# A change to a kernel

A Trainium2 kernel in Tile for eight cores. Each change is traced through the code before it is run; then its result is given, and at the end why.

## The inputs

From the reference program:

~~~python
D_MODEL = 1024
BATCH = 1
SEQ = 1024
DEPTH = 2
D_MIX = D_MODEL
N_MIXERS = 4
D_GROUP = D_MIX // N_MIXERS
MLA_HEADS = 4
MLA_Q_RANK = D_MODEL // 4
MLA_KV_RANK = D_MODEL // 8
MLA_NOPE = 64
MLA_ROPE = 32
MLA_V = D_GROUP // MLA_HEADS
ROPE_THETA = 10000.0
CONV_WIDTH = 3
CONV_CH = D_GROUP
POOL_WINDOWS = (2, 4, 8, 16)
POOL_GROUPS = len(POOL_WINDOWS)
POOL_CH = D_GROUP // POOL_GROUPS
SWA_HEADS = 4
SWA_KV_HEADS = 2
SWA_HEAD_DIM = D_GROUP // SWA_HEADS
SWA_WINDOW = 128
BLOCK = 128
D_FF = -(-8 * D_MODEL // (3 * 256)) * 256
RMS_EPS = 1e-6
IN_SPLITS = (MLA_Q_RANK, MLA_KV_RANK, MLA_ROPE,
             CONV_CH, CONV_CH, CONV_CH,
             D_GROUP,
             SWA_HEADS * SWA_HEAD_DIM,
             SWA_KV_HEADS * SWA_HEAD_DIM,
             SWA_KV_HEADS * SWA_HEAD_DIM)
D_IN = sum(IN_SPLITS)
kernel_name = "hybrid_parallel_mla_conv_pool_swa"
_drawn_inputs = setup_float32
def setup_float32(seed: int = 0) -> dict:
    key = jax.random.key(0)
    ks = jax.random.split(key, 17)
    f32 = jnp.float32
    def dense(k, shape, fan_in):
        return jax.random.normal(k, shape, f32) * fan_in ** -0.5
    def gain(k, shape):
        return 1.0 + 0.05 * jax.random.normal(k, shape, f32)
    return {
        "x": jax.random.normal(ks[0], (BATCH, SEQ, D_MODEL), f32),
        "attn_norm": gain(ks[1], (DEPTH, D_MODEL)),
        "w_in": dense(ks[2], (DEPTH, D_MODEL, D_IN), D_MODEL),
        "mla_q_norm": gain(ks[3], (DEPTH, MLA_Q_RANK)),
        "w_uq": dense(ks[4], (DEPTH, MLA_Q_RANK, MLA_HEADS * (MLA_NOPE + MLA_ROPE)), MLA_Q_RANK),
        "mla_kv_norm": gain(ks[5], (DEPTH, MLA_KV_RANK)),
        "w_ukv": dense(ks[6], (DEPTH, MLA_KV_RANK, MLA_HEADS * (MLA_NOPE + MLA_V)), MLA_KV_RANK),
        "conv_w": dense(ks[7], (DEPTH, CONV_WIDTH, CONV_CH), CONV_WIDTH),
        "pool_w": dense(ks[8], (DEPTH, POOL_GROUPS, POOL_CH, POOL_CH), POOL_CH),
        "pool_scale": gain(ks[9], (DEPTH, D_GROUP)),
        "swa_sinks": 0.5 * jax.random.normal(ks[10], (DEPTH, SWA_HEADS), f32),
        "mix_norm": gain(ks[11], (DEPTH, D_MIX)),
        "w_o": dense(ks[12], (DEPTH, D_MIX, D_MODEL), D_MIX),
        "ffn_norm": gain(ks[13], (DEPTH, D_MODEL)),
        "w_gate_up": dense(ks[14], (DEPTH, D_MODEL, 2 * D_FF), D_MODEL),
        "w_down": dense(ks[15], (DEPTH, D_FF, D_MODEL), D_FF),
        "final_norm": gain(ks[16], (D_MODEL,)),
    }
def setup_float32(seed=0):
    import zlib
    import numpy as np
    out = dict(_drawn_inputs(seed))
    spreads = {}
    factors = {'mla_q_norm': 2.682}
    for name, (base, spread) in spreads.items():
        noise = np.random.default_rng([zlib.crc32(name.encode()), seed]).standard_normal(out[name].shape)
        drawn = base * np.exp(spread * noise) if base else spread * noise
        out[name] = __import__('jax').numpy.asarray(drawn.astype(out[name].dtype))
    for name, factor in factors.items():
        out[name] = (out[name] * factor).astype(out[name].dtype)
    return out
def setup_inputs():
    return {k: jnp.asarray(v).astype(jnp.bfloat16) for k, v in setup_float32(0).items()}
~~~

## The kernel

This version passes the check below. Parts that the changes do not touch are left out, as marked.

~~~python
import math
from contextlib import ExitStack, contextmanager
import ml_dtypes
import numpy as np
import concourse.bass as bass
import concourse.replica_groups as rg
import concourse.tile as tile
from concourse import mybir
F32 = mybir.dt.float32
BF16 = mybir.dt.bfloat16
ALU = mybir.AluOpType
ACTF = mybir.ActivationFunctionType
# ... lines 13 to 16 left out
L, S, D, DIN, DFF = 2, 1024, 1024, 1952, 2816
# ... lines 18 to 23 left out
HALVES = [(0, 512), (512, 1024)]
PIECES = [(0, 512), (512, 768), (768, 1024)]
CHUNKS = [[0, 1, 2], [3, 4, 5], [6, 7, 8], [9, 10]]
HW = 516
# ... lines 28 to 34 left out
def _tables():
# ... lines 36 to 42 left out
    st = np.tile(toks.T, (4, 1)).reshape(128, 8, 128).transpose(1, 0, 2)
# ... lines 44 to 52 left out
    bias = np.zeros((8, 128, 4, 256), np.float32)
    for b in range(8):
        ok = (dist >= 0) & (dist < 128) & (b * 128 + k >= 0)
        for h in range(4):
            sl = 2.0 ** (-8.0 * (h + 1) / 4)
            bias[b, :, h] = np.where(ok, -sl * dist, NEG)
    band = np.zeros((8, 128, 2, 4, 128), np.float32)
    t = np.arange(128)[None, :]
    for b in range(8):
        for half in range(2):
            src = (np.arange(128) - (128 if half == 0 else 0))[:, None]
# ... lines 64 to 73 left out
def _route(arm, r, me=None):
    base = arm.logical - arm.logical % 8
    src = rg.logical_to_physical_core_id(arm.logical if me is None else base + me, 0)
    dst = rg.logical_to_physical_core_id(base + r, 0)
    to = rg.CoreAddress.from_physical(dst)
# ... lines 79 to 83 left out
def kernel(tc: tile.TileContext, ins: dict, outs: list) -> None:
# ... lines 85 to 87 left out
    t_mask = nc.inline_tensor(mask_np, name="t_mask")
# ... lines 89 to 93 left out
    V, A, P, T, SP = nc.vector, nc.scalar, nc.gpsimd, nc.tensor, nc.sync
    w_in, w_o, wgu, wd = ins["w_in"], ins["w_o"], ins["w_gate_up"], ins["w_down"]
    with ExitStack() as es:
        const = es.enter_context(tc.tile_pool(name="const", bufs=1))
        wpool = es.enter_context(tc.tile_pool(name="wpool", bufs=1))
        fpool = es.enter_context(tc.tile_pool(name="fpool", bufs=1))
        act = es.enter_context(tc.tile_pool(name="act", bufs=1))
        act2 = es.enter_context(tc.tile_pool(name="act2", bufs=2))
        small = es.enter_context(tc.tile_pool(name="small", bufs=4))
        ps = es.enter_context(tc.tile_pool(name="ps", bufs=2, space=bass.MemoryType.PSUM))
# ... lines 104 to 119 left out
            b = wpool.tile([128, 8, 768], BF16, name="wb")
            c = wpool.tile([128, 8, 768], BF16, name="wc", tag="wc")
# ... lines 122 to 129 left out
            w = wpool.tile([128, 8, D], BF16, name="wo", tag="wc")
# ... lines 131 to 151 left out
        wuq, wukv = [], []
        def load_up(l):
# ... lines 154 to 156 left out
            t = const.tile([128, 512], BF16, name="wukv")
            SP.dma_start(out=t[:], in_=ins["w_ukv"][l])
            wukv.append(t)
        def load_poolw(l, eng):
            for g in range(4):
                lo = (g % 2) * 64
                eng.dma_start(out=poolz[lo:lo + 64, g // 2, lo:lo + 64], in_=ins["pool_w"][l, g])
        x_bf = act.tile([128, D], BF16, name="x_bf", tag="rec0")
        SP.dma_start(out=x_bf[:], in_=ins["x"][0, :, :])
        eye = const.tile([128, 128], BF16, name="eye")
        SP.dma_start(out=eye[:], in_=t_eye[:, :])
        grow = const.tile([32, 128], BF16, name="grow")
# ... lines 169 to 171 left out
        tf = const.tile([128, 321], F32, name="tf")
        P.dma_start(out=tf[:], in_=t_f32[bass.ds(pid, 1), :, :].rearrange("o p f -> (o p) f"))
# ... lines 174 to 176 left out
        gq = const.tile([128, L, 256], BF16, name="gq")
        gkv = const.tile([128, L, 128], BF16, name="gkv")
        P.dma_start(out=gkv[:], in_=ins["mla_kv_norm"][:, :].partition_broadcast(128))
        P.dma_start(out=gq[:], in_=ins["mla_q_norm"][:, :].partition_broadcast(128))
        poolz = const.tile([128, 2, 128], BF16, name="poolz")
        V.memset(poolz[:], 0.0)
        load_up(0)
        rows = const.tile([32, 128], BF16, name="rows")
        P.dma_start(out=rows[0:12, :], in_=ins["conv_w"][:, :, :].rearrange("l w (t c) -> (l w t) c", c=128))
        P.dma_start(out=rows[12:16, :], in_=ins["pool_scale"][:, :].rearrange("l (t c) -> (l t) c", c=128))
        P.dma_start(out=rows[16:32, :], in_=ins["mix_norm"][:, :].rearrange("l (t c) -> (l t) c", c=128))
        maskt = const.tile([128, S], BF16, name="maskt")
        biast = const.tile([128, 4, 256], BF16, name="biast")
        band = const.tile([128, 2, 4, 128], BF16, name="band")
        wb, wc = load_mix(0, lambda: bulk(maskt[:], t_mask[bass.ds(pid, 1), :, :].rearrange("o p f -> (o p) f")))
        bulk(band[:], t_band[bass.ds(pid, 1), :, :].rearrange("o p (s g t) -> (o p) s g t", s=2, g=4))
# ... lines 193 to 198 stand in the diff
        ones = const.tile([128, 128], BF16, name="ones")
        V.memset(ones[:], 1.0)
        neghalf = const.tile([128, 1], F32, name="neghalf")
        V.memset(neghalf[:], -0.5)
        qrz = const.tile([128, 4, 128], BF16, name="qrz")
        qsz = const.tile([128, 4, 128], BF16, name="qsz")
        wukT = const.tile([128, 4, 128], BF16, name="wukT")
        for t in (qrz, qsz, wukT):
            V.memset(t[:], 0.0)
        par = const.tile([128, 32], F32, name="par")
        x = const.tile([128, D], F32, name="x")
        eyef = const.tile([128, 128], F32, name="eyef")
        wqr = const.tile([128, 2, 2, 128], BF16, name="wqr")
        cdiag = const.tile([128, 3, 2, 128], BF16, name="cdiag")
        def prep_qr(l):
            src = wuq[l][:].rearrange("p k (h e) -> p k h e", h=4)
            for k in range(2):
                d0 = wqr[:, k, 0, :].rearrange("p (h e) -> p h e", h=4)
                d1 = wqr[:, k, 1, :].rearrange("p (h e) -> p h e", h=4)
                P.tensor_copy(d0[:], src[:, k, :, 64:96])
                P.tensor_copy(d1[:, :, 0:16], src[:, k, :, 80:96])
                P.tensor_copy(d1[:, :, 16:32], src[:, k, :, 64:80])
        def prep_uk(l):
            pt = ps.tile([128, 2, 128], BF16, name="pt", tag="t")
            for h in range(4):
                b = (h % 2) * 64
                T.transpose(pt[b:b + 64, h // 2, :], wukv[l][:, h * 128:h * 128 + 64], eye[:])
            for h in range(4):
                b = (h % 2) * 64
                A.copy(wukT[b:b + 64, h, :], pt[b:b + 64, h // 2, :])
        def prep_conv(l):
            for w in range(3):
                for i in range(2):
                    c = l * 6 + w * 2 + i
                    P.tensor_scalar(cdiag[:, w, i, :], eye[:], par[:, c:c + 1], None, ALU.mult)
        def rstd_of(ssq, n):
            t = small.tile([128, 1], F32, name="rs_t")
            V.tensor_scalar(t[:], ssq, 1.0 / n, EPS, ALU.mult, ALU.add)
            r = small.tile([128, 1], F32, name="rs_r")
            P.tensor_tensor(r[:], t[:], neghalf[:], ALU.pow)
            return r
        def square(src, lo, hi):
            junk = act.tile([128, 512], BF16, name="junk")
            ssq = small.tile([128, 1], F32, name="ssq")
            A.activation(junk[:, 0:hi - lo], src[:, lo:hi], ACTF.Square, accum_out=ssq[:])
            return ssq
        def rms_finish(ss):
            v = small.tile([128, 1], F32, name="rs_v0")
            V.tensor_scalar(v[:], ss[0][:], 1.0 / D, EPS, ALU.mult, ALU.add)
            for i, q in enumerate(ss[1:]):
                w = small.tile([128, 1], F32, name=f"rs_v{i + 1}")
                V.scalar_tensor_tensor(w[:], q[:], 1.0 / D, v[:], ALU.mult, ALU.add)
                v = w
            r = small.tile([128, 1], F32, name="rs_r")
            P.tensor_tensor(r[:], v[:], neghalf[:], ALU.pow)
            return r, v
        def raw_T(accs, pieces, g, ready):
            xb = act.tile([128, D], BF16, name="h", tag="h")
            xT = act.tile([128, 8, 128], BF16, name="hT")
            ss, pts = [], []
            n = len(pieces)
            def evac(i):
                lo, hi = pieces[i]
                k = (hi - lo) // 128
                gc = gcol[:, g + lo // 128:g + hi // 128].unsqueeze(2).to_broadcast([128, k, 128])
                V.tensor_tensor(xT[:, lo // 128:hi // 128, :], pts[i][:, 0:k, :], gc, ALU.mult)
            def trans(i):
                lo, hi = pieces[i]
                pt = ps.tile([128, 4, 128], BF16, name="pt", tag="t")
                for k in range((hi - lo) // 128):
                    T.transpose(pt[:, k, :], xb[:, lo + k * 128:lo + (k + 1) * 128], eye[:])
# ... lines 270 to 285 stand in the diff
            if n == 2:
                evac(0)
            else:
                evac(1)
            trans(n - 1)
            evac(n - 1)
            def x_add():
                for i in range(n - 2 if n == 2 else 1, n):
                    lo, hi = pieces[i]
                    V.tensor_tensor(x[:, lo:hi], accs[i], x[:, lo:hi], ALU.add)
            return xT, ss, x_add
        def row_of(r):
            rw = act2.tile([128, 128], F32, name="rw")
            A.activation(rw[:], ones[:], ACTF.Copy, scale=r[:])
            pr = ps.tile([128, 128], F32, name="prr", tag="t")
            T.matmul(pr[:], rw[:], eyef[:], start=True, stop=True)
# ... lines 302 to 310 stand in the diff
            r, _ = rms_finish(ss)
            h = act.tile([128, D], BF16, name="h", tag="h")
            hT = act.tile([128, 8, 128], BF16, name="hT")
            V.tensor_scalar(h[:, 0:512], src[:, 0:512], r[:], None, ALU.mult)
            A.activation(h[:, 512:1024], src[:, 512:1024], ACTF.Copy, scale=r[:])
            for i in range(2):
                pt = ps.tile([128, 4, 128], BF16, name="pt", tag="t")
                for k in range(4):
                    T.transpose(pt[:, k, :], h[:, i * 512 + k * 128:i * 512 + (k + 1) * 128], eye[:])
                gc = gcol[:, g + i * 4:g + i * 4 + 4].unsqueeze(2).to_broadcast([128, 4, 128])
                V.tensor_tensor(hT[:, i * 4:i * 4 + 4, :], pt[:], gc, ALU.mult)
            return hT
# ... lines 323 to 326 left out
        def send_to(cc, dst, src, to, eight=False):
            (recv,) = cc.sems
            for arm in tc.SwitchCoreId([POOL], n=128):
                pnc, rid, m = _route(arm, to(arm.logical % 8))
                cc.remote_dma(dst, src, remote_sem=recv, pid=pnc, routing_id=rid, dma_engine_mask=_eight(m) if eight else m)
            cc.wait_inc(recv, 8 if eight else 16, acquire=[dst])
        sc = 1.0 / math.sqrt(96.0)
        gcol = const.tile([128, 32], F32, name="gcol")
        pp = ps.tile([128, 128], BF16, name="pt", tag="t")
        T.transpose(pp[:, 0:32], grow[:], eye[0:32, 0:32])
        ss = [square(x_bf, 0, 512), square(x_bf, 512, 1024)]
        A.copy(gcol[:], pp[:, 0:32])
        for l in range(L):
            def col(gi, t):
                c = 16 + l * 8 + gi * 2 + t
                return par[:, c:c + 1]
            def proj(dst, w, c0):
                for k in range(8):
                    T.matmul(dst, w[:, k, c0:c0 + 128], hT[:, k, :], start=(k == 0), stop=(k == 7))
            every = act.tile([128, 8, 384], BF16, name="every")
            with remote(every[:]) as cc:
                if l == 0:
                    hT = norm_T(x_bf, ss, 0)
                    prep_qr(0)
                else:
                    hT = xT
                    rx, vx = rms_finish(ss)
                    ev = small.tile([128, 1], F32, name="ev")
                    V.tensor_scalar(ev[:], vx[:], EPS, None, ALU.mult)
                pkv = ps.tile([128, 160], F32, name="pkv", tag="s")
                for k in range(8):
                    T.matmul(pkv[:], hT[:, k, :], wa[:, k, 256:416], start=(k == 0), stop=(k == 7))
                pcq = ps.tile([128, 256], F32, name="psb", tag="s")
                for k in range(8):
                    T.matmul(pcq[:], hT[:, k, :], wa[:, k, 0:256], start=(k == 0), stop=(k == 7))
                mine = act2.tile([128, 384], BF16, name="mine")
                junk = act.tile([128, 256], BF16, name="junk2")
                ssq = small.tile([128, 1], F32, name="ssq")
                A.activation(junk[:, 0:128], pkv[:, 0:128], ACTF.Square, accum_out=ssq[:])
                def rstd_c(q, n):
                    if l == 0:
                        return rstd_of(q, n)
                    t = small.tile([128, 1], F32, name="rs_t")
                    V.scalar_tensor_tensor(t[:], q, 1.0 / n, ev[:], ALU.mult, ALU.add)
                    r = small.tile([128, 1], F32, name="rs_r")
                    P.tensor_tensor(r[:], t[:], neghalf[:], ALU.pow)
                    return r
                r = rstd_c(ssq[:], 128)
                k1 = small.tile([128, 32], F32, name="k1")
                k2 = small.tile([128, 32], F32, name="k2")
                for o, i0, tab in ((k1[:], 128, tokC), (k2[:, 0:16], 144, tokS[:, 0:16]), (k2[:, 16:32], 128, tokS[:, 16:32])):
                    src = pkv[:, i0:i0 + tab.shape[1]]
                    if l == 0:
                        V.tensor_tensor(o, src, tab, ALU.mult)
                    else:
                        V.scalar_tensor_tensor(o, src, rx[:], tab, ALU.mult, ALU.mult)
                V.scalar_tensor_tensor(mine[:, 128:256], pkv[:, 0:128], r[:], gkv[:, l, :], ALU.mult, ALU.mult)
                krn = act.tile([128, 4, 32], BF16, name="krn")
                V.tensor_tensor(krn[:], k1[:].unsqueeze(1).to_broadcast([128, 4, 32]), k2[:].unsqueeze(1).to_broadcast([128, 4, 32]), ALU.add)
                ssq = small.tile([128, 1], F32, name="ssq")
                A.activation(junk[:], pcq[:], ACTF.Square, accum_out=ssq[:])
                ptc = ps.tile([128, 128], BF16, name="pt", tag="t")
# ... lines 389 to 404 stand in the diff
            rq = rstd_c(ssq[:], 256)
            if l == 0:
                pp = ps.tile([128, 128], BF16, name="pt", tag="t")
                T.transpose(pp[:, 0:32], rows[:], eye[0:32, 0:32])
                A.copy(par[:], pp[:, 0:32])
                prep_uk(0)
            cqn = act.tile([128, 256], BF16, name="cqn")
            V.scalar_tensor_tensor(cqn[:], pcq[:], rq[:], gq[:, l, :], ALU.mult, ALU.mult)
            if l == 0:
                prep_conv(0)
                P.tensor_copy(eyef[:], eye[:])
                P.tensor_copy(x[:], x_bf[:])
            mine2 = act2.tile([128, HW], BF16, name="mine2")
            st = {}
            def p_kv():
                pv = ps.tile([128, 256], F32, name="pg", tag="g")
                proj(pv[:, 0:128], wb, 256)
                for k in range(8):
                    T.matmul(pv[:, 128:256], hT[:, k, :], wb[:, k, 384:512], start=(k == 0), stop=(k == 7))
                A.copy(mine2[:, 0:256], pv[:])
            def p_two(name, w, c0):
                t = ps.tile([128, 2, 128], F32, name="pg", tag="g")
                proj(t[:, 0, :], w, c0)
                proj(t[:, 1, :], w, c0 + 128)
                st[name] = t
            ucs = act.tile([128, 2, 128], F32, name="ucs")
            zx = act2.tile([128, 2, 130], BF16, name="zx")
            def p_up():
                pup = ps.tile([128, 256], F32, name="pu", tag="g")
                for k in range(8):
                    T.matmul(pup[:], hT[:, k, :], wc[:, k, 512:768], start=(k == 0), stop=(k == 7))
                st["up"] = pup
# ... lines 437 to 451 stand in the diff
                b = (h % 2) * 64
                for k in range(2):
                    T.matmul(pqn[b:b + 64, h // 2, :], wuq[l][:, k, h * 96:h * 96 + 64], cqT[:, k, :], start=(k == 0), stop=(k == 1))
            for m in range(2):
                for k in range(2):
                    T.matmul(pqr[:, m, :], wqr[:, k, m, :], cqT[:, k, :], start=(k == 0), stop=(k == 1))
            qn = act.tile([128, 2, 128], BF16, name="qn")
            A.copy(qn[:], pqn[:])
            q1 = act.tile([128, 128], F32, name="q1")
            q2 = act.tile([128, 128], F32, name="q2")
# ... lines 462 to 468 stand in the diff
            for h in range(4):
                sl = slice(h * 32, (h + 1) * 32)
                V.tensor_tensor(qrz[sl, h, :], q1[sl, :], q2[sl, :], ALU.add)
            qlT = act.tile([128, 4, 128], BF16, name="qlT")
# ... lines 473 to 478 stand in the diff
            def scores(h):
                s = ps.tile([128, 1024], F32, name="psb", tag="s")
                for j in range(2):
                    T.matmul(s[:, j * 512:(j + 1) * 512], qlT[:, h, :], every[:, 4 * j:4 * j + 4, 0:128], start=True, stop=False)
                    T.matmul(s[:, j * 512:(j + 1) * 512], qrz[:, h, :], every[:, 4 * j:4 * j + 4, 256:384], start=False, stop=True)
                st["s", h] = s
            def smax(h):
                sm = act2.tile([128, 1024], F32, name="sm", tag="sm")
                mx = small.tile([128, 1], F32, name="mx")
                V.tensor_tensor_reduce(sm[:], st["s", h][:], maskt[:], 1.0, -3e38, ALU.add, ALU.max, mx[:])
                nm = small.tile([128, 1], F32, name="nm")
                V.tensor_scalar(nm[:], mx[:], -sc, None, ALU.mult)
                st["m", h] = sm, nm
            def sexp(h):
                sm, nm = st["m", h]
                pr = act2.tile([128, 1024], BF16, name="pr", tag="pr")
                A.activation(pr[:], sm[:], ACTF.Exp, bias=nm[:], scale=sc, accum_out=sumA[:, h:h + 1])
                st["p", h] = pr
            def ptrans(h):
                pr = st["p", h]
                pt = ps.tile([128, 8, 128], BF16, name="pt", tag="t")
                for j in range(8):
                    T.transpose(pt[:, j, :], pr[:, j * 128:(j + 1) * 128], eye[:])
                st["t", h] = pt
            def pcopy(h):
                V.tensor_copy(PT[:, :, h, :], st["t", h][:])
            def square_ch(y, gi):
                ysq = act2.tile([128, 2, 128], BF16, name="ysq")
                P.tensor_tensor(ysq[:], y[:], y[:], ALU.mult)
                st["q", gi] = y, ysq
            def ssq_ch(gi):
                y, ysq = st["q", gi]
# ... lines 511 to 519 stand in the diff
                pss = ps.tile([128, 128], F32, name="pss", tag="t")
                T.matmul(pss[:], rw[:], eyef[:], start=True, stop=True)
                ys = act.tile([128, 2, 128], BF16, name=f"ys{gi}")
                for t in range(2):
                    V.scalar_tensor_tensor(ys[:, t, :], y[:, t, :], col(gi, t), pss[:], ALU.mult, ALU.mult)
                st["y", gi] = ys
            def qs_evac():
                pq2 = st["qs"]
                for h in range(4):
                    b, kb = (h % 2) * 64, (h // 2) * 64
                    A.activation(qsz[kb:kb + 64, h, :], pq2[b:b + 64, h // 2, :], ACTF.Copy, scale=0.125)
            def halo_send():
                A.copy(mine2[:, 260:516], st["up"][:])
                send_to(cc, hal[:], mine2[:], lambda r: (r + 1) % 8, eight=True)
                live.close()
            scores(0)
            smax(0)
            scores(1)
            sexp(0)
            smax(1)
            if l == 1:
                p_up()
                wo = load_wo(1)
                for c in (2, 3):
                    load_gu(1, c)
                    load_dn(1, c)
                halo_send()
                scores(2)
                sexp(1)
# ... lines 549 to 557 stand in the diff
                sexp(1)
                A.copy(ucs[:], st["uc"][:])
                smax(2)
                p_two("gc", wc, 0)
                z_make()
                ptrans(0)
                p_up()
                wo = load_wo(0)
                load_dn(0, 0)
                for c in (1, 2, 3):
                    load_gu(0, c)
                    load_dn(0, c)
                sexp(2)
                halo_send()
                pcopy(0)
                scores(3)
            hP = act.tile([128, 8, 128], BF16, name="hP")
# ... lines 575 to 595 stand in the diff
                T.matmul(sw[:], eye[:], biast[:, 2 * p:2 * p + 2, :], start=True, stop=False)
                for i in range(2):
                    h = 2 * p + i
# ... lines 599 to 620 stand in the diff
            for t in range(2):
                T.matmul(pm[:, t, :], poolz[:, t, :], pb[:, t, :], start=True, stop=True)
            yc = act.tile([128, 2, 128], BF16, name="yc")
# ... lines 624 to 635 stand in the diff
                for j in range(8):
# ... lines 637 to 675 stand in the diff
                for j, vv in enumerate((hal, mine2)):
                    T.matmul(pd[:, h, :], spT[:, j, h, :], vv[:, 128 + b:192 + b], start=(j == 0), stop=(j == 1))
# ... lines 678 to 700 stand in the diff
            ydT = act.tile([128, 2, 128], BF16, name="ys3")
# ... lines 702 to 711 stand in the diff
            xT, ss, x_add = raw_T(accs, HALVES, 16 + l * 8, out_proj_3)
            rx, _ = rms_finish(ss)
            x_add()
            fgu, fdn = dict(gus), dict(dns)
            aa = act.tile([128, 2, NFT, 128], BF16, name="aa", tag="PT")
            aT = [aa[:, s] for s in range(2)]
            def gate_up(c, s, mid=None):
                n = len(CHUNKS[c])
                src = xT if s == 0 else hP
                pg = ps.tile([128, 3, 128], F32, name="pg", tag="g")
                pu = ps.tile([128, 3, 128], F32, name="pu", tag="t")
                for u, dst in ((0, pg), (1, pu)):
                    for i in range(n):
                        for k in range(8):
                            T.matmul(dst[:, i, :], fgu[c][:, k, u, i * 128:(i + 1) * 128], src[:, k, :], start=(k == 0), stop=(k == 7))
                    if u == 0 and mid is not None:
                        mid()
                g, u = pg, pu
                if s == 0:
                    rb = st["rr"][:].unsqueeze(1).to_broadcast([128, n, 128])
                    g = act2.tile([128, 3, 128], F32, name="gs", tag="sm")
                    V.tensor_tensor(g[:, 0:n], pg[:, 0:n], rb, ALU.mult)
                    u = act2.tile([128, 3, 128], F32, name="us", tag="sm")
                th = act2.tile([128, 3, 128], F32, name="th", tag="pr")
                A.activation(th[:, 0:n], g[:, 0:n], ACTF.Tanh, scale=0.5)
                if s == 0:
                    V.tensor_tensor(u[:, 0:n], pu[:, 0:n], rb, ALU.mult)
                V.scalar_tensor_tensor(th[:, 0:n], th[:, 0:n], 1.0, g[:, 0:n], ALU.add, ALU.mult)
                f0 = CHUNKS[c][0]
                V.scalar_tensor_tensor(aT[s][:, f0:f0 + n, :], th[:, 0:n], 0.5, u[:, 0:n], ALU.mult, ALU.mult)
            def send_h():
                st["rr"] = row_of(rx)
                hn = normed(xT, st["rr"])
# ... lines 745 to 747 left out
            depth[0] = 2
            if l == 0:
                wa = load_wa(1)
                load_up(1)
                wb, wc = load_mix(1, lambda: None)
                load_poolw(1, SP)
                SP.dma_start(out=fing[:], in_=ins["final_norm"][:].partition_broadcast(128))
# ... lines 755 to 762 stand in the diff
                for j in range(2):
                    down(accP[j][:], 1, cs, j * 512, (j + 1) * 512)
            rec = act.tile([128, D], BF16, name="rec")
            with remote(rec[:], ring=True) as cc:
                gate_up(1, 0)
                gate_up(0, 1)
                gate_up(1, 1)
                if l == 1:
                    fall = wpool.tile([128, 8, D], BF16, name="fall", tag="wc")
                    P.memset(fall[:, 1:8, :], 0.0)
                accP = [ps.tile([128, 512], F32, name="psb", tag="s") for _ in range(2)]
# ... lines 774 to 784 left out
                for j in range(2):
                    down(accP[j][:], 1, [2, 3], j * 512, (j + 1) * 512)
                    (A.copy if j == 0 else V.tensor_copy)(snd[:, j * 512:(j + 1) * 512], accP[j][:])
                send_to(cc, rec[:], snd[:], lambda r: r ^ 1)
            if l == L - 1:
                last = ExitStack()
                fin = last.enter_context(tc.collective(replica_groups=GROUPS, shared_outs=[fall[:]], sems=2, alternate_barrier_sems=True))
# ... lines 792 to 800 stand in the diff
            ss = []
            for i, (lo, hi) in enumerate(PIECES):
                down_o(i)
                V.tensor_tensor(x[:, lo:hi], accO[i], x[:, lo:hi], ALU.add)
                ss.append(square(x, lo, hi))
        r, _ = rms_finish(ss)
        fo = act.tile([128, D], BF16, name="fo", tag="h")
        for j in range(2):
            sl = slice(j * 512, (j + 1) * 512)
            V.scalar_tensor_tensor(fo[:, sl], x[:, sl], r[:], fing[:, sl], ALU.mult, ALU.mult)
        for arm in tc.SwitchCoreId([POOL], n=128):
# ... lines 812 to 814 left out
            for j in range(2):
                sl = slice(j * 512, (j + 1) * 512)
                if me == 0:
                    n = sum(bin(_route(arm, 0, me=k)[2]).count("1") for k in range(1, 8))
                    fin.wait_inc(fin.sems[j], n, acquire=[fall[:, :, sl]])
                else:
                    pnc, rid, m = _route(arm, 0)
                    fin.remote_dma(fall[:, me, sl], fo[:, sl], remote_sem=fin.sems[j], pid=pnc, routing_id=rid, dma_engine_mask=m)
# ... lines 823 to 825 left out
        for j in range(2):
            sl = slice(j * 512, (j + 1) * 512)
            SP.dma_start(out=ov[:, 1:5, sl], in_=fall[:, 1:5, sl])
            A.dma_start(out=ov[:, 5:8, sl], in_=fall[:, 5:8, sl])
~~~

## The check

Each version is built for the chip and then run in the instruction-level simulator with its race detector on. The run must end, and the outputs must be finite and agree with the reference within bounds. A version can fail by a data race, a semaphore race, a deadlock, NaN or inf, wrong values, a read of memory that it has not written, or a refusal by the build. The simulator fills memory that was never written with NaN and refuses most reads of bytes that still belong to an earlier tile. Tile gives a tile its slot at its first write; tiles of one tag take their slots in the order in which the code first writes them, while other ready work may be reordered; a deadlock over slots is found when the kernel is built.

## Change 1, to the kernel above

~~~diff
--- before.py
+++ after.py
@@ -193,6 +193,7 @@
         bulk(biast[:], t_bias[bass.ds(pid, 1), :, :].rearrange("o p (h k) -> (o p) h k", h=4))
         sinkb = const.tile([128, L, 4], BF16, name="sinkb")
         SP.dma_start(out=sinkb[:], in_=ins["swa_sinks"][:, :].partition_broadcast(128))
+        nsinkb = const.tile([128, L, 4], F32, name="nsinkb")
         load_poolw(0, SP)
         load_gu(0, 0)
         fing = const.tile([128, D], BF16, name="fing")
@@ -270,16 +271,20 @@
                 pts.append(pt)
             ready(0)
             for i, (lo, hi) in enumerate(pieces):
+                if i == 2:
+                    ready(2, lambda: (trans(0), trans(1)))
+                    evac(0)
                 if n == 3 and i == 0:
                     V.tensor_tensor(x[:, lo:hi], accs[i], x[:, lo:hi], ALU.add)
                     A.copy(xb[:, lo:hi], x[:, lo:hi])
                 else:
                     V.tensor_tensor(xb[:, lo:hi], accs[i], x[:, lo:hi], ALU.add)
-                if i == 1:
-                    evac(0) if n == 3 else None
                 if i < n - 1:
-                    ready(i + 1)
-                    trans(i)
+                    if n == 2:
+                        ready(1)
+                        trans(0)
+                    elif i == 0:
+                        ready(1)
                 if n == 3 or i == 1:
                     for q in ((i,) if n == 3 else (0, 1)):
                         ss.append(square(xb, *pieces[q]))
@@ -302,9 +307,11 @@
             rr = act.tile([128, 128], F32, name="rr")
             A.copy(rr[:], pr[:])
             return rr
-        def normed(xT, rr):
+        def normed(xT, rr, between=()):
             h = act.tile([128, 8, 128], BF16, name="hTn")
             for i in (0, 4):
+                for f in between if i else ():
+                    f()
                 V.tensor_tensor(h[:, i:i + 4, :], xT[:, i:i + 4, :], rr[:].unsqueeze(1).to_broadcast([128, 4, 128]), ALU.mult)
             return h
         def norm_T(src, ss, g):
@@ -389,16 +396,13 @@
                 T.transpose(ptc[:], mine[:, 128:256], eye[:])
                 ptk = ps.tile([128, 128], BF16, name="pt", tag="t")
                 T.transpose(ptk[:], krn[:].rearrange("p h e -> p (h e)"), eye[:])
+                V.tensor_copy(mine[:, 0:128], ptc[:])
+                A.copy(mine[:, 256:384], ptk[:])
                 if l == 1:
                     rr = row_of(rx)
-                V.tensor_copy(mine[:, 0:128], ptc[:])
-                A.copy(mine[:, 256:384], ptk[:])
                 (recv,) = cc.sems
                 inc = cc.remote_dma_broadcast_einops(every[:], mine[:], remote_sem=recv, repeat="R p f -> S p R f")
                 cc.wait_inc(recv, inc, acquire=[every[:]])
-                if l == 1:
-                    x_add()
-                    hT = normed(xT, rr)
             hal = act.tile([128, HW], BF16, name=f"hal{l}")
             live = ExitStack()
             cc = live.enter_context(remote(hal[:], ring=True))
@@ -437,15 +441,16 @@
             def z_make():
                 V.tensor_tensor(zx[:, :, 2:130], st["gc"][:], ucs[:], ALU.mult)
                 V.tensor_copy(mine2[:, 256:260].rearrange("p (t s) -> p t s", t=2), zx[:, :, 128:130])
-            p_kv()
+            if l == 0:
+                p_kv()
             pt = ps.tile([128, 2, 128], BF16, name="pt", tag="t")
             for k in range(2):
                 T.transpose(pt[:, k, :], cqn[:, k * 128:(k + 1) * 128], eye[:])
             cqT = act.tile([128, 2, 128], BF16, name="cqT")
-            V.tensor_copy(cqT[:], pt[:])
             if l == 1:
-                p_two("uc", wc, 256)
-                A.copy(ucs[:], st["uc"][:])
+                hT = normed(xT, rr, [lambda: V.tensor_copy(cqT[:], pt[:])])
+            else:
+                V.tensor_copy(cqT[:], pt[:])
             pqn = ps.tile([128, 2, 128], F32, name="pt", tag="t")
             pqr = ps.tile([128, 2, 128], F32, name="pg", tag="g")
             for h in range(4):
@@ -462,7 +467,7 @@
             V.tensor_tensor(q1[:], pqr[:, 0, :], cosT, ALU.mult)
             V.tensor_tensor(q2[:], pqr[:, 1, :], sinT, ALU.mult)
             if l == 1:
-                p_two("gc", wc, 0)
+                p_kv()
             pls = [ps.tile([128, 2, 128], F32, name="pl", tag="t"), ps.tile([128, 2, 128], F32, name="pl", tag="t")]
             for h in range(4):
                 T.matmul(pls[h // 2][:, h % 2, :], wukT[:, h, :], qn[:, h // 2, :], start=True, stop=True)
@@ -473,6 +478,10 @@
             A.copy(qlT[:, 0:2, :], pls[0][:])
             A.copy(qlT[:, 2:4, :], pls[1][:])
             if l == 1:
+                x_add()
+                p_two("uc", wc, 256)
+                A.copy(ucs[:], st["uc"][:])
+                p_two("gc", wc, 0)
                 z_make()
             PT = act.tile([128, 8, 4, 128], BF16, name="PT", tag="PT")
             sumA = small.tile([128, 4], F32, name="sumA")
@@ -511,9 +520,11 @@
                 pss = ps.tile([128, 1], F32, name="pss", tag="t")
                 for t in range(2):
                     T.matmul(pss[:], ysq[:, t, :], ones[:, 0:1], start=(t == 0), stop=(t == 1))
-                r = rstd_of(pss[:], 256)
+                st["r", gi] = y, rstd_of(pss[:], 256)
+            def rw_ch(gi):
+                y, r = st["r", gi]
                 rw = act2.tile([128, 128], F32, name="rw")
-                P.tensor_scalar(rw[:], ones[:], r[:], None, ALU.mult)
+                A.activation(rw[:], ones[:], ACTF.Copy, scale=r[:])
                 st["r", gi] = y, rw
             def scale_ch(gi):
                 y, rw = st["r", gi]
@@ -549,9 +560,9 @@
                 smax(2)
                 ptrans(0)
                 pcopy(0)
+                scores(3)
+                sexp(2)
                 p_two("qs", wb, 0)
-                sexp(2)
-                scores(3)
             else:
                 p_two("uc", wc, 256)
                 scores(2)
@@ -575,21 +586,16 @@
             live = ExitStack()
             cc = live.enter_context(remote(hP[:], ring=True))
             smax(3)
-            ptrans(1)
             if l == 0:
                 p_two("qs", wb, 0)
             qs_evac()
+            ptrans(1)
             pcopy(1)
             sexp(3)
             ptrans(2)
             V.tensor_scalar(zx[:, :, 0:2], hal[:, 256:260].rearrange("p (t s) -> p t s", t=2), halo1, None, ALU.mult)
-            pcp = ps.tile([128, 2, 128], F32, name="pg", tag="g")
-            for g in range(4):
-                b = (g % 2) * 64
-                for i, src in enumerate((hal, mine2)):
-                    T.matmul(pcp[b:b + 64, g // 2, :], src[:, 260 + g * 64:324 + g * 64], band[:, i, g, :], start=(i == 0), stop=(i == 1))
-            pb = act.tile([128, 2, 128], BF16, name="pb")
-            A.copy(pb[:], pcp[:])
+            if l == 0:
+                V.tensor_scalar(nsinkb[:], sinkb[:], -1.0, None, ALU.mult)
             sws = []
             for p in range(2):
                 sw = ps.tile([128, 2, 256], F32, name="pg", tag="g")
@@ -599,22 +605,39 @@
                     T.matmul(sw[:, i, 0:128], qsz[:, h, :], hal[:, 0:128], start=False, stop=False)
                     T.matmul(sw[:, i, 128:256], qsz[:, h, :], mine2[:, 0:128], start=False, stop=(i == 1))
                 sws.append(sw)
-            pgb = ps.tile([128, 2, 128], F32, name="psb", tag="s")
-            proj(pgb[:, 0, :], wb, 512)
-            proj(pgb[:, 1, :], wb, 640)
-            ptrans(3)
             m4 = small.tile([128, 4], F32, name="m4")
             for p in range(2):
                 V.tensor_reduce(m4[:, 2 * p:2 * p + 2], sws[p][:], AX.X, ALU.max)
-            V.tensor_tensor(m4[:], m4[:], sinkb[:, l, :], ALU.max)
             nm4 = small.tile([128, 4], F32, name="nm4")
-            V.tensor_scalar(nm4[:], m4[:], -1.0, None, ALU.mult)
+            V.scalar_tensor_tensor(nm4[:], m4[:], -1.0, nsinkb[:, l, :], ALU.mult, ALU.min)
             es4 = small.tile([128, 4], F32, name="es4")
             V.tensor_tensor(es4[:], nm4[:], sinkb[:, l, :], ALU.add)
+            pcp = ps.tile([128, 2, 128], F32, name="pt", tag="t")
+            for g in range(4):
+                b = (g % 2) * 64
+                for i, src in enumerate((hal, mine2)):
+                    T.matmul(pcp[b:b + 64, g // 2, :], src[:, 260 + g * 64:324 + g * 64], band[:, i, g, :], start=(i == 0), stop=(i == 1))
+            pb = act.tile([128, 2, 128], BF16, name="pb")
+            A.copy(pb[:], pcp[:])
+            sp = act.tile([128, 4, 256], BF16, name="sp")
+            sm4 = small.tile([128, 4], F32, name="sm4")
+            for h in range(4):
+                A.activation(sp[:, h, :], sws[h // 2][:, h % 2, :], ACTF.Exp, bias=nm4[:, h:h + 1], accum_out=sm4[:, h:h + 1])
+            A.activation(es4[:], es4[:], ACTF.Exp)
             pcopy(2)
+            pgc = ps.tile([128, 4, 128], F32, name="psb", tag="s")
+            proj(pgc[:, 0, :], wb, 512)
+            proj(pgc[:, 1, :], wb, 640)
+            for t in range(2):
+                for w in range(3):
+                    T.matmul(pgc[:, 2 + t, :], cdiag[:, w, t, :], zx[:, t, w:w + 128], start=(w == 0), stop=(w == 2))
+            ptrans(3)
+            pcopy(3)
             gbt = act.tile([128, 2, 128], F32, name="gbt")
-            V.tensor_copy(gbt[:], pgb[:])
-            pcopy(3)
+            V.tensor_copy(gbt[:], pgc[:, 0:2, :])
+            yb = act.tile([128, 2, 128], BF16, name="yb")
+            V.tensor_tensor(yb[:], pgc[:, 2:4, :], gbt[:], ALU.mult)
+            square_ch(yb, 1)
             rcA = small.tile([128, 4], F32, name="rcA")
             V.reciprocal(rcA[:], sumA[:])
             pm = ps.tile([128, 2, 128], F32, name="pt", tag="t")
@@ -624,12 +647,6 @@
             for t in range(2):
                 c = 12 + l * 2 + t
                 A.activation(yc[:, t, :], pm[:, t, :], ACTF.Copy, scale=par[:, c:c + 1])
-            square_ch(yc, 2)
-            sp = act.tile([128, 4, 256], BF16, name="sp")
-            sm4 = small.tile([128, 4], F32, name="sm4")
-            for h in range(4):
-                A.activation(sp[:, h, :], sws[h // 2][:, h % 2, :], ACTF.Exp, bias=nm4[:, h:h + 1], accum_out=sm4[:, h:h + 1])
-            A.activation(es4[:], es4[:], ACTF.Exp)
             olT = act.tile([128, 4, 128], BF16, name="olT")
             pos = [ps.tile([128, 2, 128], F32, name="psb", tag="s") for _ in range(2)]
             def pv_pair(p):
@@ -637,39 +654,26 @@
                     T.matmul(pos[p][:], every[:, j, 128:256], PT[:, j, 2 * p:2 * p + 2, :], start=(j == 0), stop=(j == 7))
             pv_pair(0)
             pv_pair(1)
-            pcc = ps.tile([128, 2, 128], F32, name="pt", tag="t")
-            for t in range(2):
-                for w in range(3):
-                    T.matmul(pcc[:, t, :], cdiag[:, w, t, :], zx[:, t, w:w + 128], start=(w == 0), stop=(w == 2))
             V.tensor_copy(olT[:, 0:2, :], pos[0][:])
             A.copy(olT[:, 2:4, :], pos[1][:])
-            yb = act.tile([128, 2, 128], BF16, name="yb")
-            V.tensor_tensor(yb[:], pcc[:], gbt[:], ALU.mult)
-            square_ch(yb, 1)
-            ssq_ch(2)
-            pa = ps.tile([128, 4, 64], F32, name="psb", tag="s")
-            for h in range(4):
-                T.matmul(pa[:, h, :], olT[:, h, :], wukv[l][:, h * 128 + 64:h * 128 + 128], start=True, stop=True)
+            ssq_ch(1)
+            square_ch(yc, 2)
             pt = ps.tile([128, 2, 4, 128], BF16, name="pt", tag="t")
             for h in range(4):
                 for j in range(2):
                     T.transpose(pt[:, j, h, :], sp[:, h, j * 128:(j + 1) * 128], eye[:])
+            V.tensor_tensor(sm4[:], sm4[:], es4[:], ALU.add)
             spT = act.tile([128, 2, 4, 128], BF16, name="spT")
+            V.tensor_copy(spT[:], pt[:])
+            V.reciprocal(sm4[:], sm4[:])
+            pa = ps.tile([128, 4, 64], F32, name="psb", tag="s")
+            for h in range(4):
+                T.matmul(pa[:, h, :], olT[:, h, :], wukv[l][:, h * 128 + 64:h * 128 + 128], start=True, stop=True)
             ya = act.tile([128, 4, 64], BF16, name="ya")
             V.tensor_tensor(ya[:], pa[:], rcA[:].unsqueeze(2).to_broadcast([128, 4, 64]), ALU.mult)
-            V.tensor_copy(spT[:], pt[:])
+            rw_ch(1)
             ssa = small.tile([128, 1], F32, name="ssa")
             A.activation(junk[:], ya[:].rearrange("p h e -> p (h e)"), ACTF.Square, accum_out=ssa[:])
-            V.tensor_tensor(sm4[:], sm4[:], es4[:], ALU.add)
-            V.reciprocal(sm4[:], sm4[:])
-            ssq_ch(1)
-            pta = ps.tile([128, 2, 128], BF16, name="pt", tag="t")
-            for t in range(2):
-                T.transpose(pta[:, t, :], ya[:].rearrange("p h e -> p (h e)")[:, t * 128:(t + 1) * 128], eye[:])
-            yaT = act.tile([128, 2, 128], BF16, name="ys0")
-            for t in range(2):
-                A.activation(yaT[:, t, :], pta[:, t, :], ACTF.Copy, scale=col(0, t))
-            st["y", 0] = yaT
             pd = ps.tile([128, 4, 64], F32, name="pt", tag="t")
             for h in range(4):
                 b = (h // 2) * 64
@@ -678,23 +682,30 @@
             yd = act.tile([128, 4, 64], BF16, name="yd")
             V.tensor_tensor(yd[:], pd[:], sm4[:].unsqueeze(2).to_broadcast([128, 4, 64]), ALU.mult)
             ssd = small.tile([128, 1], F32, name="ssd")
-            A.activation(junk[:], yd[:].rearrange("p h e -> p (h e)"), ACTF.Square, accum_out=ssd[:])
-            scale_ch(2)
+            ydf = yd[:].rearrange("p h e -> p (h e)")
+            junkd = act.tile([128, 256], BF16, name="junkd")
+            V.tensor_tensor_reduce(junkd[:], ydf, ydf, 1.0, 0.0, ALU.mult, ALU.add, ssd[:])
             rd = rstd_of(ssd[:], 256)
+            ssq_ch(2)
             ra = rstd_of(ssa[:], 256)
+            pta = ps.tile([128, 2, 128], BF16, name="pt", tag="t")
+            for t in range(2):
+                T.transpose(pta[:, t, :], ya[:].rearrange("p h e -> p (h e)")[:, t * 128:(t + 1) * 128], eye[:])
+            yaT = act.tile([128, 2, 128], BF16, name="ys0")
+            for t in range(2):
+                A.activation(yaT[:, t, :], pta[:, t, :], ACTF.Copy, scale=col(0, t))
+            st["y", 0] = yaT
+            scale_ch(1)
             ydn = act.tile([128, 256], BF16, name="ydn")
-            V.tensor_scalar(ydn[:], yd[:].rearrange("p h e -> p (h e)"), rd[:], None, ALU.mult)
+            V.tensor_scalar(ydn[:], ydf, rd[:], None, ALU.mult)
+            rw_ch(2)
             acca = [ps.tile([128, 512], F32, name="acc", tag="g") for _ in range(2)]
             accs = [ps.tile([128, 512], F32, name="psb", tag="s")[:] for _ in range(2)]
             def out_proj(gi, first=False, last=False):
                 for a, (lo, hi) in zip(accs, HALVES):
                     for t in range(2):
                         T.matmul(a, st["y", gi][:, t, :], wo[:, 2 * gi + t, lo:hi], start=(first and t == 0), stop=(last and t == 1))
-            for j in range(2):
-                for t in range(2):
-                    T.matmul(acca[j][:], yaT[:, t, :], wo[:, t, j * 512:(j + 1) * 512], start=(t == 0), stop=(t == 1))
-            out_proj(2, first=True)
-            scale_ch(1)
+            out_proj(1, first=True)
             ptd = ps.tile([128, 2, 128], BF16, name="pt", tag="t")
             for t in range(2):
                 T.transpose(ptd[:, t, :], ydn[:, t * 128:(t + 1) * 128], eye[:])
@@ -702,10 +713,13 @@
             for t in range(2):
                 A.activation(ydT[:, t, :], ptd[:, t, :], ACTF.Copy, scale=col(3, t))
             st["y", 3] = ydT
+            scale_ch(2)
             for j in range(2):
                 sl = slice(j * 512, (j + 1) * 512)
+                for t in range(2):
+                    T.matmul(acca[j][:], yaT[:, t, :], wo[:, t, sl], start=(t == 0), stop=(t == 1))
                 V.scalar_tensor_tensor(x[:, sl], acca[j][:], ra[:], x[:, sl], ALU.mult, ALU.add)
-            out_proj(1)
+            out_proj(2)
             def out_proj_3(i):
                 if i == 0:
                     out_proj(3, last=True)
@@ -755,8 +769,10 @@
                 for c in (0, 1):
                     load_gu(1, c)
                     load_dn(1, c)
-            def down(acc, s, cs, lo, hi):
+            def down(acc, s, cs, lo, hi, mid=None):
                 for c in cs:
+                    if c == 2 and mid is not None:
+                        mid()
                     for i, ft in enumerate(CHUNKS[c]):
                         T.matmul(acc, aT[s][:, ft, :], fdn[c][:, i, lo:hi], start=(ft == 0), stop=(ft == NFT - 1))
             def down_p(cs):
@@ -792,9 +808,9 @@
             accO = [ps.tile([128, 512], F32, name="psb", tag="s")] + [ps.tile([128, 512], F32, name="acc", tag="g") for _ in range(2)]
             accO = [a[:, 0:hi - lo] for a, (lo, hi) in zip(accO, PIECES)]
             V.tensor_tensor(x[:], x[:], rec[:], ALU.add)
-            def down_o(i):
+            def down_o(i, mid=None):
                 lo, hi = PIECES[i]
-                down(accO[i], 0, [0, 1, 2, 3], lo, hi)
+                down(accO[i], 0, [0, 1, 2, 3], lo, hi, mid)
             if l == 0:
                 xT, ss, x_add = raw_T(accO, PIECES, 8, down_o)
                 continue
~~~

### Trace

1. Hunks, in order.
 - @193: new const tile `nsinkb` [128,2,4] F32.
 - @270: `raw_T` with three pieces: `ready(2, lambda)`, `trans(0)`, `trans(1)` inside it, `evac(0)` at i=2 (PSUM tag "t").
 - @302: `normed` gets `between`.
 - @389: `row_of(rx)` after the `mine` copies; `x_add` and `normed` leave the remote block.
 - @437, @462, @473: at l=1, `p_kv`, `p_two` and `x_add` move (tag "g").
 - @511: `ssq_ch` is split and `rw_ch` goes to ScalarE.
 - @549, @575: `scores(3)`, `sexp(2)`, `qs`, `ptrans(1)` are reordered; `nsinkb` is written.
 - @599, @624, @637: `pcp` goes to tag "t", `pgb` and `pcc` merge into `pgc` (tag "s"), exps come earlier.
 - @678, @702: `junkd` with `tensor_tensor_reduce`; output projection order becomes 1, a, 2, 3.
 - @755, @792: `down` and `down_o` take `mid`.

2. `raw_T`, n=3. Trip i=0: `x` is added in place, `xb[:,0:512]` copied, `ready(1)`. Trip i=1: `xb[:,512:768]` added, no transpose. Trip i=2: `down(accO[2], 0, [0,1,2,3], ...)` calls `mid()` at c=2, so `trans(0)` then `trans(1)` append pts[0], pts[1] after both `xb` ranges have been written in program order. Then `evac(0)`, the add of 768:1024, `evac(1)`, `trans(2)`, `evac(2)`. Are three "t" tiles needed at once? No: `trans(2)` follows `evac(0)`, which frees slot 0. Do the transposes break accO[2]'s open group? They write the banks of tag "t"; accO[2] is in tag "g", and the Trainium skill's PSUM page limits a clear to the bank written. Closed.

3. `raw_T`, n=2: `ready(0)`; i=0 gives `ready(1)`, `trans(0)`; i=1 squares both; the tail runs `evac(0)`, `trans(1)`, `evac(1)`. `out_proj_3(i)` receives one argument only, and `ready(2, ...)` is never reached. The final loop calls `down_o(i)` with `mid=None`. Closed.

4. l=1 front. Tag "t" first writes run ptc, ptk, prr, pt (cq), pqn, pls twice. prr needs ptc read: `V.tensor_copy(mine[:, 0:128], ptc[:])` now stands before it. pt needs ptk read by `A.copy(mine[:, 256:384], ptk[:])`. `normed` copies `cqT` between its halves, before the pqn matmuls read it. `for f in between if i else ()` parses as a conditional iterable, so `f` runs once, at i=4. `hT = normed(...)` is bound before `p_kv()`, `p_two` and `p_up` run at l=1, and these closures read the current `hT`. pkv and pcq still use `xT`, as their `rx` and `ev` corrections require.

5. Tag "g" at the same place is the main suspicion. accO[1] and accO[2] fill both slots, and their last readers are in `x_add`: `range(1, 3)`, `V.tensor_tensor(x[:, lo:hi], accs[i], x[:, lo:hi], ALU.add)`. The code now writes pqr and p_kv's tile, both "g", before it reaches `x_add`. Does pqr wait for a release that waits for pqr? The operands of `x_add` are accO[1], accO[2] and `x`, all complete by the end of the previous layer; it allocates no tile and reads nothing made from pqr. The first `q1` op needs pqr and so is not ready. Tile fixes only the order of first writes within a tag; ready work may go ahead, so both adds can be scheduled on VectorE while pqr lacks a slot. No `SwitchCoreId` block stands between pqr and `x_add`; `halo_send` comes later. There is no cycle.

6. Continuing in "g": pqr, p_kv, uc, gc, up, qs, sw0, sw1, acca twice. uc needs q1 and q2 to have read pqr; gc needs `A.copy(mine2[:, 0:256], pv[:])`; up needs the `ucs` copy; qs needs `z_make`; sw0 needs the `mine2[:, 260:516]` copy; sw1 needs `qs_evac`; acca needs the exps over `sws`. Each reader precedes its successor in the code and depends on no later "g" tile. `z_make` follows gc and ucs, and precedes `halo_send`, so mine2[256:260] is filled before it is sent. `load_wo(1)` in tag "wc" still follows `p_up`, the last reader of `wc`.

7. Softmax order, l=1: `ptrans(0)`, `pcopy(0)`, `scores(3)`, `sexp(2)`. scores(3) reuses the slot of scores(1), read by `smax(1)`. `sexp(2)` needs the pr of head 0, read by `ptrans(0)`. `sexp(3)` follows `ptrans(1)`. Closed.

8. Sinks. `nsinkb` is written at l=0 by VectorE from the loaded `sinkb`, ahead of its read, and persists in const. nm4 = min(-m4, -sink) = -max(m4, sink), equal to the old pair of ops. `es4` = nm4 + sink, then Exp, before its addition to `sm4`. All operands are in SBUF.

9. Tag "t" later: T1, T2, pcp, T3, pm, pss(1), pt of sp, pd, pss(2), pta, scale(1), ptd, scale(2). pcp follows `pcopy(1)`; T3 follows `pcopy(2)`; pm follows the `pb` copy; pss(1) follows `pcopy(3)`; pt of sp follows `yc`. Then rstd frees pss(1), `spT` frees pt, `yd` frees pd, and so on. No reader depends on a later "t" tile. pt [128,2,4,128] BF16 is 2048 bytes, one bank.

10. Tag "s": pgc is 4*128*4 = 2048 bytes, one bank. Its four groups run one after another; a later start clears bits, not the finished sums. `yb` takes `pgc[:, 2:4, :]` from PSUM and `gbt` from SBUF, so one PSUM input. zx[:, :, 0:2] is written before the cdiag matmuls. pos[0] follows scores(3) once `smax(3)` has read it; pos[1] follows pgc, whose readers `gbt` and `yb` are earlier. pa follows the `olT` copy of pos[0]; accs follow pos[1] and pa.

11. Norms. `ssq_ch(1)` stores (y, r), and `rw_ch(1)` replaces it with (y, rw) before `scale_ch(1)`; gi=2 runs likewise: ssq, rw, scale. `A.activation(rw[:], ones[:], ACTF.Copy, scale=r[:])` has the form of `row_of`. Four rs_r tiles may live at once: r1, rd, r2, ra, against four bufs; the next, in `rms_finish`, follows the readers of r1. `square_ch(yb, 1)` and `square_ch(yc, 2)` use two ysq slots.

12. `V.tensor_tensor_reduce(junkd[:], ydf, ydf, 1.0, 0.0, ALU.mult, ALU.add, ssd[:])` follows the argument order of `smax`: scale, initial value, two ops, accumulator. It gives the sum of squares. Is the bf16 output a low-precision accumulation? The sum goes to `ssd`, F32; `junkd` holds only products and is never read. Both inputs are the same SBUF tile, so their start quadrants agree. Added SBUF is 512 + 32 bytes per partition, small.

13. Output projection. `out_proj(1, first=True)` starts both accs; 2 adds; 3 stops. `st["y",1]` and `st["y",2]` exist before their use. acca's two groups are separate tiles and are scaled by `ra` into `x`. At l=1 `x_add` precedes this read of `x` in program order, so the tracked dependency keeps the residual right.

14. Weighing. Every moved read has its writer earlier under the same name, and no slot cycle was found. The riskiest access is pqr taking a "g" slot ahead of `x_add`; it closes because `x_add` depends only on finished accO tiles and `x`. The smaller risk is the builder's view of `junkd`, answered by the F32 `ssd`. The forecast is that the version passes.

Verdict before the run: it passes the check (chance of passing: 82 in 100).

### Result

The version deadlocked.

~~~text
concourse.bass_interp.DeadlockException: Deadlock detected!
Tile wo_1990 (needed by I-1991, InstDMACopy from kernel.py::108) is waiting for a slot of tag 'wc' of pool 'wpool' (bufs=1); all of that tag's slots are held by wc_1143.
Tile pg_1868 (needed by I-1877, InstMatmult from kernel.py::462) is waiting for a slot of tag 'g' of pool 'ps' (bufs=2); all of that tag's slots are held by acc_1719, acc_1720.
If the tiles on a line above must be live at the same time, raise bufs= for their tag or give some of them another tag.
Core 0, ins I-1878, InstMatmult from kernel.py::462 deadlocked waiting for instruction I-1877, InstMatmult from kernel.py::462 to start in instruction I-1878
Core 0, ins I-1879, InstMatmult from kernel.py::462 deadlocked waiting for instruction I-1878, InstMatmult from kernel.py::462 to start in instruction I-1879
Core 0, ins I-1885, InstTensorTensor from kernel.py::467 deadlocked waiting for instruction I-1878, InstMatmult from kernel.py::462 to complete in instruction I-1885
Core 0, ins I-1885, InstTensorTensor from kernel.py::467 deadlocked waiting for instruction I-1880, InstMatmult from kernel.py::462 to complete in instruction I-1885
Core 0, ins I-1886, InstTensorTensor from kernel.py::468 deadlocked waiting for instruction I-1880, InstMatmult from kernel.py::462 to complete in instruction I-1886
Core 0, ins I-1886, InstTensorTensor from kernel.py::468 deadlocked waiting for instruction I-1885, InstTensorTensor from kernel.py::467 to start in instruction I-1886
Core 0, ins I-1888, InstMatmult from kernel.py::352 deadlocked waiting for instruction I-1880, InstMatmult from kernel.py::462 to start in instruction I-1888
Core 0, ins I-1888, InstMatmult from kernel.py::352 deadlocked waiting for instruction I-1877,
~~~

## Trying a fix

Step 5 examined this wait but closed it wrongly. Tile pg_1868 is pqr: its first matmul, I-1877, needs a "g" slot, and acc_1719 and acc_1720, which are accO[1] and accO[2], hold both. At l=1 their last readers are the adds in `x_add()`, which the change moved from before pqr to after the `qlT` copies. VectorE meets `q1` and `q2` (I-1885, I-1886) first, and these wait for pqr's matmuls; I-1886 also waits for I-1885 to start, which is queue order. The adds stayed behind them, since `tc.manual_schedule(engines=set(ENGINES))` in this kernel keeps each engine in the written order. wo_1990 is a consequence: wc_1143 is freed only after the stalled `p_up()`. The message is cut after I-1888. A repair must issue `x_add()` before pqr and `q1`. Directly after `normed` keeps it outside the remote block and behind `cqT` and `hT`.

~~~diff
--- before.py
+++ after.py
@@ -450,4 +450,5 @@
             if l == 1:
                 hT = normed(xT, rr, [lambda: V.tensor_copy(cqT[:], pt[:])])
+                x_add()
             else:
                 V.tensor_copy(cqT[:], pt[:])
@@ -479,5 +480,4 @@
             A.copy(qlT[:, 2:4, :], pls[1][:])
             if l == 1:
-                x_add()
                 p_two("uc", wc, 256)
                 A.copy(ucs[:], st["uc"][:])
~~~

The two adds read finished accO tiles and `x`, so both "g" slots come free before pqr, and `p_kv`, uc, gc and up follow in turn, which releases `wc`. No tile or byte is added. Recounting "g", "t", "s", "pr" and "rs_r" in code order finds every old reader ahead of the next first write. What remains is a fault that the deadlock hid, most likely in the new `tensor_tensor_reduce` or in a left-out line; that risk is modest. Chance of passing: 87 in 100.

The patched version passed the check.

The pass confirms that the late `x_add()` call closed the cycle; no chip ran the patched version. The patch cures the fault for the check. It gives up only the call's place behind the `qlT` copies. "A repair must issue `x_add()` before pqr and `q1`" is too strict: it is enough that the adds precede `q1` on VectorE. Directly before `hT = normed(...)` would serve too, though it was not run.

## Why change 1 failed

The message supplies the deciding rule: slot waits and the order on one engine together form the cycle. Its printed lines stop before the adds appear; the repair, which moves only the `x_add()` call and passes, bears out that last link.

The kernel before the change called `x_add()` right after the broadcast, before `p_kv` or pqr took a "g" slot, and that protected these lines.

On a chip. The build stops while the instructions are being ordered, so no program exists and nothing reaches a chip.

The trace in hindsight. Step 5 went wrong. It found the exact place, then closed it with "ready work may go ahead, so both adds can be scheduled on VectorE while pqr lacks a slot." That took for granted that the adds could overtake `V.tensor_tensor(q1[:], pqr[:, 0, :], cosT, ALU.mult)`, but `tc.manual_schedule(engines=set(ENGINES))` in this kernel keeps each engine in the written order. Data dependencies of the adds were checked; their place behind q1 and q2 on the same engine was not.

The printed order was enough to show the danger: two slots, both held, the next first write of the tag at pqr, its VectorE readers next, and only then `x_add()`, whose adds are the last readers of both tiles.

Step 14 repeated the error by closing its riskiest access with the same argument. Step 6 rests on step 5, since its chain starts with pqr having obtained a slot. The patched version leaves the change's other slot chains as they were, and it passed.

To carry over. When a change moves the last reader of a tile past the first write of a later tile of the same full tag, check whether that reader now stands behind an instruction on its own engine that needs the later tile. Where `tc.manual_schedule` orders that engine, do not count on the scheduler to lift it forward.
